# A change to a kernel

A Trainium2 kernel in Tile for eight cores. Each change is traced through the code before it is run; then its result is given, and at the end why.

## The inputs

From the reference program:

~~~python
D_MODEL = 1024
BATCH = 1
SEQ = 512
DEPTH = 1
LRU_HEADS = 8
LRU_BLOCK = D_MODEL // 8
D_LRU = LRU_HEADS * LRU_BLOCK
CONV_GROUPS = 4
D_CONV = CONV_GROUPS * (D_MODEL // 8)
D_MIX = D_LRU + D_CONV
D_IN = 2 * D_LRU + 3 * D_CONV
IN_SPLITS = (D_LRU, 2 * D_LRU, 2 * D_LRU + D_CONV, 2 * D_LRU + 2 * D_CONV)
LRU_CONV_W = 4
LRU_PADS = ((LRU_CONV_W - 1, 0), (0, LRU_CONV_W - 1))
LRU_C = 8.0
SHORT_CONV_W = 3
PEER_HEADS = 8
PEER_QDIM = 256
PEER_HALF = PEER_QDIM // 2
N_KEYS = 128
N_EXPERTS = N_KEYS * N_KEYS
PEER_TOPK = 16
PEER_CHUNK = 128
LN_EPS = 1e-5
RMS_EPS = 1e-6
ALPHA = (2.0 * DEPTH) ** 0.25
BETA = (8.0 * DEPTH) ** -0.25
kernel_name = "hymba_griffin_shortconv_peer_encoder_block"
_drawn_inputs = setup_float32
def setup_float32(seed: int = 0) -> dict:
    key = jax.random.key(0)
    ks = jax.random.split(key, 28)
    f32 = jnp.float32
    L = DEPTH
    def nrm(k, shape, scale):
        return jax.random.normal(k, shape, f32) * scale
    a0 = jax.random.uniform(ks[10], (L, 2, D_LRU), f32, minval=0.9, maxval=0.999)
    p = a0 ** (1.0 / LRU_C)
    lam = jnp.log(p) - jnp.log1p(-p)
    return {
        "x": nrm(ks[0], (BATCH, SEQ, D_MODEL), 1.0),
        "ln_emb_g": 1.0 + nrm(ks[1], (D_MODEL,), 0.02),
        "ln_emb_b": nrm(ks[2], (D_MODEL,), 0.02),
        "w_in": nrm(ks[3], (L, D_MODEL, D_IN), D_MODEL ** -0.5),
        "lru_conv_w": nrm(ks[4], (L, 2, LRU_CONV_W, D_LRU), LRU_CONV_W ** -0.5),
        "lru_conv_b": nrm(ks[5], (L, 2, D_LRU), 0.01),
        "lru_wa": nrm(ks[6], (L, 2, LRU_HEADS, LRU_BLOCK, LRU_BLOCK), LRU_BLOCK ** -0.5),
        "lru_ba": nrm(ks[7], (L, 2, D_LRU), 0.01),
        "lru_wx": nrm(ks[8], (L, 2, LRU_HEADS, LRU_BLOCK, LRU_BLOCK), LRU_BLOCK ** -0.5),
        "lru_bx": nrm(ks[9], (L, 2, D_LRU), 0.01),
        "lru_lambda": lam,
        "conv_w": nrm(ks[11], (L, SHORT_CONV_W, D_CONV), SHORT_CONV_W ** -0.5),
        "norm_lru_g": 1.0 + nrm(ks[12], (L, D_LRU), 0.02),
        "norm_conv_g": 1.0 + nrm(ks[13], (L, D_CONV), 0.02),
        "w_out": nrm(ks[14], (L, D_MIX, D_MODEL), BETA * D_MIX ** -0.5),
        "ln1_g": 1.0 + nrm(ks[15], (L, D_MODEL), 0.02),
        "ln1_b": nrm(ks[16], (L, D_MODEL), 0.02),
        "peer_wq": nrm(ks[17], (L, D_MODEL, PEER_HEADS * PEER_QDIM), D_MODEL ** -0.5),
        "peer_k1": nrm(ks[18], (L, N_KEYS, PEER_HALF), PEER_HALF ** -0.5),
        "peer_k2": nrm(ks[19], (L, N_KEYS, PEER_HALF), PEER_HALF ** -0.5),
        "peer_u": nrm(ks[20], (L, N_EXPERTS, D_MODEL), D_MODEL ** -0.5),
        "peer_v": nrm(ks[21], (L, N_EXPERTS, D_MODEL), BETA),
        "ln2_g": 1.0 + nrm(ks[22], (L, D_MODEL), 0.02),
        "ln2_b": nrm(ks[23], (L, D_MODEL), 0.02),
    }
def setup_float32(seed=0):
    import zlib
    import numpy as np
    out = dict(_drawn_inputs(seed))
    spreads = {}
    factors = {'lru_ba': 20.279, 'lru_bx': 6.741, 'norm_conv_g': 2.694, 'ln2_g': 7.967, 'ln2_b': 8.217}
    for name, (base, spread) in spreads.items():
        noise = np.random.default_rng([zlib.crc32(name.encode()), seed]).standard_normal(out[name].shape)
        drawn = base * np.exp(spread * noise) if base else spread * noise
        out[name] = __import__('jax').numpy.asarray(drawn.astype(out[name].dtype))
    for name, factor in factors.items():
        out[name] = (out[name] * factor).astype(out[name].dtype)
    return out
def setup_inputs():
    return {k: jnp.asarray(v).astype(jnp.bfloat16) for k, v in setup_float32(0).items()}
~~~

## The kernel

This version passes the check below. Parts that the changes do not touch are left out, as marked.

~~~python
from contextlib import ExitStack
import concourse.bass as bass
import concourse.tile as tile
from concourse import mybir
from concourse.masks import make_identity
AF = mybir.ActivationFunctionType
ALU = mybir.AluOpType
AX = mybir.AxisListType
F32 = mybir.dt.float32
BF = mybir.dt.bfloat16
I32 = mybir.dt.int32
U32 = mybir.dt.uint32
# ... lines 13 to 31 left out
def kernel(tc, ins, outs):
    nc = tc.nc
    out = outs[0]
    V, A, P, T = nc.vector, nc.scalar, nc.gpsimd, nc.tensor
    pid = nc.sync.partition_id()
    D = nc.sync.dma_start
    es = ExitStack()
    es.enter_context(tc.manual_schedule())
    P0 = es.enter_context(tc.sbuf_pool(name="p0", bufs=1))
    PS = es.enter_context(tc.psum_pool(name="ps", bufs=2))
    def mm(name):
        return PS.tile([128, 512], F32, name=name, tag="mm", bufs=4)
    def sm(name):
        return PS.tile([128, 512], F32, name=name, tag="sm", bufs=2)
    def tp(name, n=1024):
        return PS.tile([128, n], BF, name=name, tag="tp", bufs=2)
    identf = P0.tile([128, 128], F32, name="identf")
    identb = P0.tile([128, 128], BF, name="identb")
    onesf = P0.tile([128, 128], F32, name="onesf")
    onesb = P0.tile([128, 1], BF, name="onesb")
    mhalf = P0.tile([128, 8], F32, name="mhalf")
    sel64 = P0.tile([128, 64], BF, name="sel64")
    f64 = P0.tile([128, 64], F32, name="f64")
    f32_ = P0.tile([128, 32], F32, name="f32")
    f16 = P0.tile([128, 16], F32, name="f16")
    pair2 = P0.tile([128, 2, 64], F32, name="pair2")
    pair4 = P0.tile([128, 4, 32], F32, name="pair4")
    sel32 = P0.tile([128, 32], BF, name="sel32")
    iotaI = P0.tile([128, 128], I32, name="iotaI")
    iota16 = P0.tile([128, 16], BF, name="iota16")
    hmask = P0.tile([128, 2], BF, name="hmask")
    yr = P0.tile([128, 8, 64], BF, name="yr")
    ycr = P0.tile([64, 8, 64], BF, name="ycr")
    str_ = P0.tile([128, 8, 2], F32, name="str")
    H1T = P0.tile([128, 8, 8, 64], BF, name="H1T")
    UT = P0.tile([128, 16, 8, 128], BF, name="UT")
    h1 = P0.tile([128, 512], F32, name="h1")
    hT = P0.tile([128, 2, 8, 64], BF, name="hT")
    h1c = P0.tile([128, 4, 256], F32, name="h1c")
    g2 = P0.tile([128, 256], BF, name="g2")
    b2 = P0.tile([128, 256], BF, name="b2")
    kk = P0.tile([128, 2, 128], BF, name="kk")
    kT = P0.tile([128, 2, 128], BF, name="kT")
    rq = es.enter_context(tc.sbuf_pool(name="wqp", bufs=1, side="right"))
    wq = rq.tile([128, 8, 2048], BF, name="wq")
    wqf = wq[:].rearrange("p a c -> p (a c)")
    rs = ExitStack()
    W = rs.enter_context(tc.sbuf_pool(name="wp", bufs=1, side="right"))
    g1 = W.tile([128, 512], BF, name="g1")
    b1 = W.tile([128, 512], BF, name="b1")
    wol = W.tile([128, 8, 1024], BF, name="wol")
    woc = W.tile([64, 8, 1024], BF, name="woc")
    hres = W.tile([128, 512], F32, name="hres")
    e1 = ExitStack()
    E = e1.enter_context(tc.sbuf_pool(name="early", bufs=1))
    make_identity(nc, identf[:])
    V.tensor_copy(identb[:], identf[:])
    VG = E.tile([16, 128], BF, name="VG")
    VR = E.tile([21, 128], BF, name="VR")
    xt = E.tile([128, 4, 1024], BF, name="xt")
    win = E.tile([128, 8, 448], BF, name="win")
    wiv = ins["w_in"][0].rearrange("(a p) c -> p a c", p=128)
    def x_load(i):
        D(out=xt[:, i, :], in_=ins["x"][0, i * 128:(i + 1) * 128, :])
    D(out=VG[0:8, :], in_=ins["ln_emb_g"][:].rearrange("(r c) -> r c", r=8))
    D(out=VG[8:16, :], in_=ins["ln_emb_b"][:].rearrange("(r c) -> r c", r=8))
    x_load(0)
    x_load(1)
    D(out=win[:, :, 0:128], in_=wiv[:, :, bass.ds(pid * 128, 128)])
    x_load(2)
    x_load(3)
    V.memset(VR[:], 0.0)
    D(out=VR[0:8, :], in_=ins["lru_conv_w"][0].rearrange("d k c -> (d k) c"))
    for n, off in enumerate((2560, 3072)):
        D(out=win[:, :, 256 + n * 64:320 + n * 64], in_=wiv[:, :, bass.ds(pid * 64 + off, 64)])
    D(out=VR[8:10, :], in_=ins["lru_conv_b"][0])
    D(out=VR[10:12, :], in_=ins["lru_ba"][0])
    D(out=VR[12:14, :], in_=ins["lru_bx"][0])
    D(out=VR[14:16, :], in_=ins["lru_lambda"][0])
    D(out=VR[16:17, :], in_=ins["norm_lru_g"][:, :])
    D(out=VR[17:20, 0:64], in_=ins["conv_w"][0])
    D(out=VR[20:21, 0:64], in_=ins["norm_conv_g"][:, :])
    wa = E.tile([128, 2, 128], BF, name="wa")
    wx = E.tile([128, 2, 128], BF, name="wx")
    D(out=wa[:], in_=ins["lru_wa"][0].rearrange("d h i j -> i (d h) j"))
    D(out=wx[:], in_=ins["lru_wx"][0].rearrange("d h i j -> i (d h) j"))
    D(out=win[:, :, 128:256], in_=wiv[:, :, bass.ds(pid * 128 + 1024, 128)])
    D(out=win[:, :, 384:448], in_=wiv[:, :, bass.ds(pid * 64 + 2048, 64)])
# ... lines 120 to 126 stand in the diff
        D(out=un[j], in_=ins["peer_u"][0, j * 128:(j + 1) * 128, :])
    def u_tile(j, eng):
        ps = tp("ups")
        for dt in range(8):
            T.transpose(ps[:, dt * 128:(dt + 1) * 128], un[j][:, dt * 128:(dt + 1) * 128], identb[:])
        src = ps[:].rearrange("p (a b) -> p a b", a=8)
        if eng is A:
            A.copy(UT[:, j, :, :], src)
        else:
            V.tensor_copy(UT[:, j, :, :], src)
        if j % 2 and j < NW:
            q_load(j // 2, 0)
        if j == NW - 1:
            for dt in range(NW // 2, 8):
                q_load(dt, 0)
            for dt in range(8):
                q_load(dt, 1)
# ... lines 144 to 164 stand in the diff
        return t[:, dt, :].rearrange("p (g n c) -> p g n c", g=2, n=2)[:, :, n, :]
    def q_load(dt, n):
        D(out=q_cols(wq[:], dt, n), in_=q_cols(wqv, dt, n))
    V.memset(onesf[:], 1.0)
    V.memset(onesb[:], 1.0)
    V.memset(mhalf[:], -0.5)
    P.iota(iotaI[:], [[1, 128]], base=0, channel_multiplier=0)
    P.iota(iota16[:], [[1, 16]], base=0, channel_multiplier=0, allow_small_or_imprecise_dtypes=True)
    P.memset(h1c[:], 0.0)
    warm = P0.tile([128, 2], F32, name="warm")
    V.memset(warm[:], 1.0)
    A.activation(warm[:, 0:1], warm[:, 1:2], AF.Sqrt)
    V.tensor_tensor(f64[:], identf[:, 0:64], identf[:, 64:128], ALU.add)
    V.tensor_tensor(f32_[:], f64[:, 0:32], f64[:, 32:64], ALU.add)
    V.tensor_tensor(f16[:], f32_[:, 0:16], f32_[:, 16:32], ALU.add)
    V.tensor_copy(sel64[:], f64[:])
    V.memset(sel32[:], 0.0)
    V.tensor_copy(sel32[:, 0:16], f16[:])
    V.tensor_scalar(pair2[:], f64[:].unsqueeze(1).to_broadcast([128, 2, 64]), 0.5, None, ALU.mult)
    V.tensor_scalar(pair4[:], f32_[:].unsqueeze(1).to_broadcast([128, 4, 32]), 0.25, None, ALU.mult)
# ... lines 185 to 192 stand in the diff
    V.tensor_scalar(GB[:, :, 2], vps[:, 0:8], -1.0, None, ALU.mult)
    V.tensor_scalar(GB[:, :, 3], vps[:, 0:8], -1.0, None, ALU.mult)
    V.tensor_copy(GB[:, :, 4], vps[:, 8:16])
    V.tensor_copy(gb16[:], vps[:, 0:8])
    ones2 = E.tile([5, 128], BF, name="ones2")
    V.memset(ones2[:], 0.0)
    V.memset(ones2[0:2, :], 1.0)
    wg = E.tile([128, 8, 448], BF, name="wg")
    def wscale(c0, n):
        P.tensor_tensor(wg[:, :, c0:c0 + n], win[:, :, c0:c0 + n],
                        gb16[:].unsqueeze(2).to_broadcast([128, 8, n]), ALU.mult)
    wscale(0, 128)
    wscale(256, 128)
    mv = E.tile([128, 4, 2], F32, name="mv")
    xT = E.tile([128, 8, 512], BF, name="xT")
    for i in range(4):
        ps = tp("xps")
        for dt in range(8):
            T.transpose(ps[:, dt * 128:(dt + 1) * 128], xt[:, i, dt * 128:(dt + 1) * 128], identb[:])
        A.copy(xT[:, :, i * 128:(i + 1) * 128], ps[:].rearrange("p (a b) -> p a b", a=8))
        st = E.tile([128, 2, 6], F32, name="st", bufs=2)
# ... lines 214 to 219 stand in the diff
    A.activation(std[:], ve[:], AF.Sqrt)
    st5 = E.tile([128, 4, 5], BF, name="st5")
    V.tensor_copy(st5[:, :, 2], mv[:, :, 0])
    V.tensor_tensor(st5[:, :, 3], mv[:, :, 0], st5[:, :, 2], ALU.subtract)
    rstd = E.tile([128, 4], F32, name="rstd")
    V.reciprocal(rstd[:], std[:])
    V.tensor_copy(st5[:, :, 0], rstd[:])
    V.tensor_tensor(st5[:, :, 1], rstd[:], st5[:, :, 0], ALU.subtract)
    V.tensor_copy(st5[:, :, 4], std[:])
    CB = E.tile([5, 448], BF, name="CB")
    rowsb = E.tile([5, 512], BF, name="rowsb")
    Rb = E.tile([128, 512], F32, name="Rb")
    def cproj(c0, n):
        ps = sm("cps")
# ... lines 234 to 303 stand in the diff
    uu = th[:, 2:4, :]
    hh = a2
    pri = []
    for d in range(2):
        ps = mm("ri")
# ... lines 309 to 340 stand in the diff
    ys = E.tile([128, 8, 64], BF, name="ys")
    ysq = E.tile([128, 512], BF, name="ysq")
    V.tensor_tensor(yl[:], hh[:, 0, :], hh[:, 1, :], ALU.add)
    V.scalar_tensor_tensor(ys[:].rearrange("p a b -> p (a b)"), yl[:], col(16), gl[:], ALU.mult, ALU.mult)
    col1 = tc.collective(replica_groups=GROUPS, shared_outs=[yr[:], ycr[:], str_[:], H1T[:]], sems=4)
# ... lines 346 to 358 stand in the diff
        for j in range(8):
            T.matmul(o[:, 2 * j:2 * j + 1], ysq[:, j * 64:(j + 1) * 64], onesb[:], start=True, stop=True)
    for n in range(2):
        o = sps[n * 64:(n + 1) * 64, :]
        for j in range(8):
            T.matmul(o[:, 2 * j + 1:2 * j + 2], ycq[:, j * 64:(j + 1) * 64], onesb[0:64, :], start=True, stop=True)
    sts = E.tile([128, 8, 2], F32, name="sts")
    V.tensor_copy(sts[:], sps[:, 0:16].rearrange("p (a b) -> p a b", a=8))
    inc_s = cc.remote_dma_broadcast_einops(str_[:], sts[:], remote_sem=sst, rearrange="R p S f -> S p R f")
# ... lines 368 to 398 stand in the diff
    A.copy(kT[:], kps[:, 0:256].rearrange("p (a b) -> p a b", a=2))
    e1.close()
    L = es.enter_context(tc.sbuf_pool(name="late", bufs=1, reuse_waits="tile"))
    ACTT = L.tile([128, 16, 512], BF, name="ACTT")
# ... lines 403 to 410 stand in the diff
        for n in range(2):
            T.matmul(pc[n * 64:(n + 1) * 64, :], ycr[:, r, :], woc[:, r, n * 512:(n + 1) * 512], start=r == 0, stop=r == 7)
    for r in range(8):
        for n in range(2):
            T.matmul(pl[n * 64:(n + 1) * 64, :], yr[:, r, :], wol[:, r, n * 512:(n + 1) * 512], start=r == 0, stop=r == 7)
    st2 = W.tile([128, 2], F32, name="st2")
    V.tensor_reduce(st2[:], str_[:].rearrange("p r k -> p k r"), AX.X, ALU.add)
    V.tensor_scalar(st2[:, 0:1], st2[:, 0:1], 1.0 / 1024, 1e-6, ALU.mult, ALU.add)
    V.tensor_scalar(st2[:, 1:2], st2[:, 1:2], 1.0 / 512, 1e-6, ALU.mult, ALU.add)
# ... lines 420 to 434 stand in the diff
    V.scalar_tensor_tensor(hi[:], h1[:], rr, b1[:], ALU.mult, ALU.add)
    V.scalar_tensor_tensor(h1[:], h1[:], rr, b1[:], ALU.mult, ALU.add)
    V.tensor_tensor(lo[:], h1[:], hi[:], ALU.subtract)
    for w, src in enumerate((hi, lo)):
        ps = tp("hps")
        for k in range(4):
            T.transpose(ps[:, k * 128:(k + 1) * 128], src[:, k * 128:(k + 1) * 128], identb[:])
# ... lines 442 to 447 stand in the diff
    P.iota(iota[:], [[1, 128], [0, 16]], base=0, channel_multiplier=0, allow_small_or_imprecise_dtypes=True)
    for q in range(4):
        for ch in range(4):
            o = (q // 2) * 64 + ch * 16
            D(out=h1c[q * 32:q * 32 + 16, ch, :], in_=h1[o:o + 16, (q % 2) * 256:(q % 2) * 256 + 256])
    bcast(g2, ins["ln2_g"][0], 4)
    bcast(b2, ins["ln2_b"][0], 4)
    def v_load(q):
        A.dma_start(out=VV[:, q * 2:(q + 1) * 2, :],
                    in_=ins["peer_v"][0, q * 256:(q + 1) * 256, :].rearrange("(a p) d -> p a d", p=128))
    rs.close()
    M = es.enter_context(tc.sbuf_pool(name="mid", bufs=1, side="right", reuse_waits="tile"))
    Yr = M.tile([128, 4, 1024], BF, name="Yr")
    FIN = M.tile([128, 4, 8, 256], BF, name="FIN")
    qhi = M.tile([128, 1024], BF, name="qhi")
    qlo = M.tile([128, 1024], BF, name="qlo")
    S = M.tile([128, 8, 128], F32, name="S")
    vv = M.tile([128, 8, 16], F32, name="vv")
    ii = M.tile([128, 8, 16], I32, name="ii")
    i_f = M.tile([128, 8, 16], BF, name="i_f")
    cd = M.tile([128, 4, 112], F32, name="cd")
    tv = M.tile([128, 4, 16], F32, name="tv")
    def q_part(qp, b):
        h4, hf = b // 2, b % 2
# ... lines 472 to 479 stand in the diff
        s = slice(n * 512, (n + 1) * 512)
        A.copy(qhi[:, s], qp[:])
        V.tensor_tensor(qlo[:, s], qp[:], qhi[:, s], ALU.subtract)
    def scores(n):
        ps = mm("sc")
        for b in range(4):
            o = (n * 4 + b) * 128
            T.matmul(ps[:, b * 128:(b + 1) * 128], qhi[:, o:o + 128], kT[:, b % 2, :], start=True, stop=False)
            T.matmul(ps[:, b * 128:(b + 1) * 128], qlo[:, o:o + 128], kT[:, b % 2, :], start=False, stop=True)
        V.scalar_tensor_tensor(S[:, n * 4:(n + 1) * 4, :].bitcast(I32),
                               ps[:].rearrange("p (a b) -> p a b", a=4).bitcast(I32), -128,
                               iotaI[:].unsqueeze(1).to_broadcast([128, 4, 128]), ALU.bitwise_and, ALU.bitwise_or)
    def topk1(n):
        for b in range(n * 4, n * 4 + 4):
            V.max(vv[:, b, 0:8], S[:, b, :])
            V.match_replace(S[:, b, :], vv[:, b, 0:8], S[:, b, :], NEG)
            V.max(vv[:, b, 8:16], S[:, b, :])
    def topk2(n):
        hs = slice(n * 2, n * 2 + 2)
        v1, v2 = vv[:, n * 4:n * 4 + 4:2, :], vv[:, n * 4 + 1:n * 4 + 4:2, :]
        V.tensor_tensor(cd[:, hs, 0:64].rearrange("p h (a b) -> p h a b", a=4),
                        v1[:, :, 0:4].unsqueeze(3).to_broadcast([128, 2, 4, 16]),
                        v2.unsqueeze(2).to_broadcast([128, 2, 4, 16]), ALU.add)
        V.tensor_tensor(cd[:, hs, 64:112].rearrange("p h (a b) -> p h a b", a=12),
                        v1[:, :, 4:16].unsqueeze(3).to_broadcast([128, 2, 12, 4]),
                        v2[:, :, 0:4].unsqueeze(2).to_broadcast([128, 2, 12, 4]), ALU.add)
        V.scalar_tensor_tensor(cd[:, hs, :].bitcast(I32), cd[:, hs, :].bitcast(I32), -128,
                               iotaI[:, 0:112].unsqueeze(1).to_broadcast([128, 2, 112]),
                               ALU.bitwise_and, ALU.bitwise_or)
        for h in range(n * 2, n * 2 + 2):
            V.max(tv[:, h, 0:8], cd[:, h, :])
            V.match_replace(cd[:, h, :], tv[:, h, 0:8], cd[:, h, :], NEG)
            V.max(tv[:, h, 8:16], cd[:, h, :])
    qp = [mm("q0"), mm("q1")]
    for b in range(4):
        q_part(qp[0], b)
    q_split(qp[0], 0)
    q_part(qp[1], 4)
    q_part(qp[1], 5)
    scores(0)
    topk1(0)
    q_part(qp[1], 6)
    q_part(qp[1], 7)
    q_split(qp[1], 1)
    col2 = tc.collective(replica_groups=GROUPS, shared_outs=[Gr[:], Yr[:], FIN[:]], sems=12)
    cc = col2.__enter__()
    sems = cc.sems
    def act(j, parts=()):
        ps = mm("ac")
        for dt in range(8):
            T.matmul(ps[:].rearrange("p (r t) -> p r t", r=8), UT[:, j, dt, :], H1T[:, :, dt, :],
                     start=dt == 0, stop=dt == 7)
            if dt % 4 == 3 and len(parts) > dt // 4:
                parts[dt // 4]()
        A.activation(ACTT[:, j, :], ps[:], AF.Gelu)
    A.activation(warm[:, 0:1], warm[:, 1:2], AF.Gelu)
    act(0)
    for q in range(8):
        v_load(q)
    scores(1)
# ... lines 540 to 547 stand in the diff
    ex = M.tile([128, 4, 16], F32, name="ex")
    V.tensor_tensor(ex[:], tv[:], tv[:, :, 0:1].to_broadcast([128, 4, 16]), ALU.subtract)
    A.activation(ex[:], ex[:], AF.Exp)
    pos_ = M.tile([128, 64], I32, name="pos")
    pos = pos_[:]
    V.tensor_scalar(pos, tv[:].rearrange("p h k -> p (h k)").bitcast(I32), 127, None, ALU.bitwise_and)
    s4 = M.tile([128, 64], I32, name="s4")
    s2_ = M.tile([128, 64], I32, name="s2")
    am = M.tile([128, 64], BF, name="am")
    bm = M.tile([128, 64], I32, name="bm")
    bmf = M.tile([128, 64], BF, name="bmf")
    V.tensor_scalar(s4[:], pos, 4, None, ALU.arith_shift_right)
    V.tensor_scalar(s2_[:], pos, 2, None, ALU.arith_shift_right)
    V.scalar_tensor_tensor(am[:], s2_[:], -12.0, s4[:], ALU.add, ALU.max)
    V.tensor_scalar(bm[:], pos, 64.0, 12.0, ALU.is_lt, ALU.mult)
    V.scalar_tensor_tensor(bm[:], bm[:], 3, pos, ALU.bitwise_or, ALU.bitwise_and)
    V.tensor_copy(bmf[:], bm[:])
    for w, (src, off) in enumerate(((am, 0), (bmf, 1))):
        eq = S[:].rearrange("p b k -> p (b k)").bitcast(BF)[:, w * 1024:w * 1024 + 1024].rearrange(
            "p (h k a) -> p h k a", h=4, k=16)
        V.tensor_tensor(eq, src[:].rearrange("p (h k) -> p h k", h=4).unsqueeze(3).to_broadcast([128, 4, 16, 16]),
                        iota16[:].unsqueeze(1).unsqueeze(1).to_broadcast([128, 4, 16, 16]), ALU.is_equal)
        V.tensor_tensor(eq, eq, i_f[:, off::2, :].unsqueeze(2).to_broadcast([128, 4, 16, 16]), ALU.mult)
        with nc.allow_low_precision(reason="sum with a single nonzero term, an integer below 128"):
            V.tensor_reduce(val[:, w, :].rearrange("p (h k) -> p h k", h=4), eq, AX.X, ALU.add)
    zz = M.tile([128, 4], F32, name="zz")
    V.tensor_reduce(zz[:], ex[:], AX.X, ALU.add)
    V.reciprocal(zz[:], zz[:])
    V.tensor_tensor(val[:, 2, :].rearrange("p (h k) -> p h k", h=4), ex[:],
                    zz[:].unsqueeze(2).to_broadcast([128, 4, 16]), ALU.mult)
# ... lines 578 to 585 stand in the diff
    ID = M.tile([128, 3, 64], BF, name="ID")
    V.tensor_copy(ID[:], ips[:, 0:192].rearrange("p (a b) -> p a b", a=3))
    def wqv_(o):
        return wqf[:, o * 2048:(o + 1) * 2048]
    onehot = {}
    def hot(ch):
        o1 = wqv_(ch % 2).rearrange("p (i t) -> p i t", t=16)
        o2 = wqv_(2 + ch % 2).rearrange("p (i t) -> p i t", t=16)
        ts = slice(ch * 16, (ch + 1) * 16)
        def bc(q):
            return ID[:, q, ts].unsqueeze(1).to_broadcast([128, 128, 16])
        V.tensor_tensor(o1, iota[:], bc(0), ALU.is_equal)
        V.tensor_tensor(o2, iota[:], bc(1), ALU.is_equal)
        V.tensor_tensor(o1, o1, bc(2), ALU.mult)
        onehot[ch] = (o1, o2)
    def gate_part(ch, t4):
        def run():
            o1, o2 = onehot[ch]
            gs = wqv_(4 + ch % 2).rearrange("p (c i t) -> p c i t", c=8, i=16)
            ps = sm("gp")
            for t in range(4):
                tt = t4 * 4 + t
                T.matmul(ps[:, t * 128:(t + 1) * 128], o2[:, :, tt], o1[:, :, tt], start=True, stop=True)
            A.copy(gs[:, :, :, t4 * 4:t4 * 4 + 4].rearrange("p c i t -> p t (c i)"),
                   ps[:].rearrange("p (t c) -> p t c", t=4))
        return run
    def gsend(ch):
        gs = wqv_(4 + ch % 2).rearrange("p (c f) -> p c f", c=8)
        return cc.remote_dma_broadcast_einops(Gr[:, ch, :, :], gs, remote_sem=sems[ch], rearrange="R p S f -> S p R f")
    def gwait(ch, inc):
        cc.wait_inc(sems[ch], inc, acquire=[Gr[:, ch, :, :]])
    gas = {}
    def gact(ch, half):
        if half == 0:
            gas[ch] = wqv_(6 + ch % 2).rearrange("p (j r t) -> p j r t", j=16, r=8)
        js = slice(half * 8, half * 8 + 8)
        V.tensor_tensor(gas[ch][:, js], Gr[:, ch, :, :].rearrange("p r (j t) -> p j r t", j=16)[:, js],
# ... lines 623 to 649 stand in the diff
        for j in range(j0, j1):
            for n in range(2):
# ... lines 652 to 661 stand in the diff
        pf = sm("pf")
        for q in range(4):
            T.matmul(pf[q * 32:(q + 1) * 32, 0:256], sel32[:], Yr[:, ch, q * 256:(q + 1) * 256], start=True, stop=True)
        x2 = M.tile([128, 256], F32, name="x2", bufs=2)
        V.scalar_tensor_tensor(x2[:], h1c[:, ch, :], ALPHA, pf[:, 0:256], ALU.mult, ALU.add)
        x2t[ch] = (x2, ln_moments(M, x2[:], f"l2{ch}"))
    def ln2b(ch):
        x2, m = x2t[ch]
        mu, rr = ln_finish(M, m, pair4, f"l2{ch}")
        V.scalar_tensor_tensor(x2[:], x2[:], mu, g2[:], ALU.subtract, ALU.mult)
        fo = M.tile([128, 256], BF, name="fo", bufs=2)
        V.scalar_tensor_tensor(fo[:], x2[:], rr, b2[:], ALU.mult, ALU.add)
        fin_inc[ch] = cc.remote_dma_broadcast_einops(FIN[:, ch, :, :], fo[:], remote_sem=sems[8 + ch],
                                                     repeat="R p f -> S p R f")
    ov = out[0].rearrange("(r c t) (q d) -> c q t r d", r=8, c=4, q=4)
    def store(ch):
        cc.wait_inc(sems[8 + ch], fin_inc[ch], acquire=[FIN[:, ch, :, :]])
        for q in range(4):
# ... lines 680 to 696 stand in the diff
    cc.wait_inc(sems[7], yinc, acquire=[Yr[:, 3, :]])
    ln2a(3)
    ln2b(3)
    store(3)
    col2.__exit__(None, None, None)
    es.close()
~~~

## The check

Each version is built for the chip and then run in the instruction-level simulator with its race detector on. The run must end, and the outputs must be finite and agree with the reference within bounds. A version can fail by a data race, a semaphore race, a deadlock, NaN or inf, wrong values, a read of memory that it has not written, or a refusal by the build. The simulator fills memory that was never written with NaN and refuses most reads of bytes that still belong to an earlier tile. Tile gives a tile its slot at its first write; tiles of one tag take their slots in the order in which the code first writes them, while other ready work may be reordered; a deadlock over slots is found when the kernel is built.

## Change 1, to the kernel above

~~~diff
--- before.py
+++ after.py
@@ -120,7 +120,7 @@
     def bcast(t, ap, q):
         n = 1024 // q
         D(out=t[:], in_=ap.rearrange("(q c) -> q c", q=q).unsqueeze(1).to_broadcast([q, 128 // q, n]))
-    NW = 13
+    NW = 12
     un = [wqf[:, j * 1024:(j + 1) * 1024] for j in range(NW)]
     un += [P0.tile([128, 1024], BF, name=f"un{b}")[:] for b in range(16 - NW)]
     def u_load(j):
@@ -144,21 +144,21 @@
     xo = E.tile([128, 512], BF, name="xo")
     g0 = E.tile([128, 512], BF, name="g0")
     b0 = E.tile([128, 512], BF, name="b0")
-    for j in range(6):
-        u_load(j)
+    for n in range(2):
+        D(out=xo[n * 64:(n + 1) * 64, :], in_=ins["x"][0, bass.ds(pid * 64, 64), n * 512:(n + 1) * 512])
     D(out=kk[:, 0, :], in_=ins["peer_k1"][0])
     D(out=kk[:, 1, :], in_=ins["peer_k2"][0])
-    D(out=woc[:], in_=ins["w_out"][0, 1024:1536, :].rearrange("(r p) d -> p r d", p=64))
-    for n in range(2):
-        D(out=xo[n * 64:(n + 1) * 64, :], in_=ins["x"][0, bass.ds(pid * 64, 64), n * 512:(n + 1) * 512])
     bcast(g0, ins["ln_emb_g"][:], 2)
     bcast(b0, ins["ln_emb_b"][:], 2)
+    bcast(g1, ins["ln1_g"][0], 2)
+    bcast(b1, ins["ln1_b"][0], 2)
+    for j in range(5):
+        u_load(j)
+    D(out=woc[:], in_=ins["w_out"][0, 1024:1536, :].rearrange("(r p) d -> p r d", p=64))
     for n in range(2):
         D(out=wol[:, n * 4:(n + 1) * 4, :],
           in_=ins["w_out"][0, n * 512:(n + 1) * 512, :].rearrange("(r p) d -> p r d", p=128))
-    bcast(g1, ins["ln1_g"][0], 2)
-    bcast(b1, ins["ln1_b"][0], 2)
-    for j in range(6, 16):
+    for j in range(5, 16):
         u_load(j)
     wqv = ins["peer_wq"][0].rearrange("(a p) c -> p a c", p=128)
     def q_cols(t, dt, n):
@@ -185,8 +185,35 @@
     V.memset(hmask[:], 0.0)
     V.memset(hmask[0:64, 0:1], 1.0)
     V.memset(hmask[64:128, 1:2], 1.0)
+    def ln_moments(pool, src, name):
+        st = pool.tile([128, 6], F32, name=name + "s")
+        V.bn_stats(st[:], src)
+        m = pool.tile([128, 2], F32, name=name + "m")
+        V.bn_aggr(m[:], st[:])
+        V.scalar_tensor_tensor(m[:, 1:2], m[:, 0:1], m[:, 0:1], m[:, 1:2], ALU.mult, ALU.add)
+        return m
+    def ln_finish(pool, m, pair, name):
+        ps = sm(name + "p")
+        T.matmul(ps[:, 0:2], pair[:].rearrange("p a b -> p (a b)"), m[:], start=True, stop=True)
+        r = pool.tile([128, 4], F32, name=name + "r")
+        V.tensor_copy(r[:, 0:2], ps[:, 0:2])
+        V.scalar_tensor_tensor(r[:, 2:3], r[:, 0:1], r[:, 0:1], r[:, 1:2], ALU.mult, ALU.subtract)
+        V.tensor_scalar(r[:, 2:3], r[:, 2:3], -1.0, 1e-5, ALU.mult, ALU.add)
+        A.activation(r[:, 2:3], r[:, 2:3], AF.Sqrt)
+        V.reciprocal(r[:, 3:4], r[:, 2:3])
+        return r[:, 0:1], r[:, 3:4]
+    def ln_stats(pool, src, pair, name):
+        return ln_finish(pool, ln_moments(pool, src, name), pair, name)
+    zt = P0.tile([128, 512], BF, name="zt")
+    V.memset(zt[:], 0.0)
+    def busy(n):
+        ps = sm("busy")
+        for _ in range(n):
+            T.matmul(ps[:], identb[:], zt[:], start=True, stop=True)
+    busy(3)
     vps = tp("vps")
     T.transpose(vps[:, 0:16], VG[:], identb[0:16, 0:16])
+    busy(2)
     GB = E.tile([128, 8, 5], BF, name="GB")
     gb16 = E.tile([128, 8], BF, name="gb16")
     V.memset(GB[:], 0.0)
@@ -214,6 +241,8 @@
         for s in range(2):
             V.bn_stats(st[:, s, :], xt[:, i, s * 512:(s + 1) * 512])
         V.bn_aggr(mv[:, i, :], st[:])
+        if i == 1:
+            busy(6)
     ve = E.tile([128, 4], F32, name="ve")
     V.tensor_scalar(ve[:], mv[:, :, 1], 1e-5, None, ALU.add)
     std = E.tile([128, 4], F32, name="std")
@@ -234,70 +263,73 @@
         for dt in range(8):
             T.matmul(ps[0:5, 0:n], GB[:, dt, :], win[:, dt, c0:c0 + n], start=dt == 0, stop=dt == 7)
         A.copy(CB[:, c0:c0 + n], ps[0:5, 0:n])
-    def zbegin(c0, n, name):
+    def zmore(ps, c0, n, d0, d1=8):
+        for dt in range(d0, d1):
+            T.matmul(ps[0:n, :], wg[:, dt, c0:c0 + n], xT[:, dt, :], start=dt == 0, stop=False)
+    def zbegin(c0, n, name, d1=8):
         ps = mm(name)
-        for dt in range(8):
-            T.matmul(ps[0:n, :], wg[:, dt, c0:c0 + n], xT[:, dt, :], start=dt == 0, stop=False)
+        zmore(ps, c0, n, 0, d1)
         return ps
     def zend(ps, c0, n):
         T.matmul(ps[0:n, :], CB[:, c0:c0 + n], rowsb[:], start=False, stop=True)
         return ps
+    def col(i, n=128):
+        return VC[0:n, i:i + 1]
     cproj(0, 128)
+    vps2 = tp("vps2")
+    T.transpose(vps2[:, 0:21], VR[:], identb[0:21, 0:21])
     rps = tp("rps")
+    busy(3)
     for i in range(4):
         T.transpose(rps[0:5, i * 128:(i + 1) * 128], st5[:, i, :], identb[:])
-    V.tensor_copy(rowsb[:], rps[0:5, 0:512])
-    zx = zbegin(0, 128, "zx")
+    zx = zbegin(0, 128, "zx", 4)
     Rps = mm("Rps")
     T.matmul(Rps[:], ones2[:], rowsb[:], start=True, stop=True)
+    zmore(zx, 0, 128, 4)
     zend(zx, 0, 128)
-    A.copy(Rb[:], Rps[:])
-    vps2 = tp("vps2")
-    T.transpose(vps2[:, 0:21], VR[:], identb[0:21, 0:21])
+    cproj(128, 320)
     VC = E.tile([128, 21], F32, name="VC")
+    V.tensor_copy(rowsb[:], rps[0:5, 0:512])
     V.tensor_copy(VC[:], vps2[:, 0:21])
-    def col(i, n=128):
-        return VC[0:n, i:i + 1]
     hb = E.tile([128, 4], F32, name="hb")
     V.tensor_scalar(hb[:], VC[:, 10:14], 0.5, None, ALU.mult)
     dw = E.tile([128, 8, 128], BF, name="dw")
-    for k in range(8):
-        V.tensor_scalar(dw[:, k, :], identb[:], col(k), None, ALU.mult)
     spl = E.tile([128, 2], F32, name="spl")
     A.activation(spl[:], VC[:, 14:16], AF.Softplus, scale=-1.0)
     c4 = E.tile([128, 2], F32, name="c4")
+    A.copy(Rb[:], Rps[:])
+    A.activation(warm[:, 0:1], warm[:, 1:2], AF.Exp)
+    for k in range(8):
+        V.tensor_scalar(dw[:, k, :], identb[:], col(k), None, ALU.mult)
     xrp = E.tile([128, 518], BF, name="xrp")
     P.memset(xrp[:, 0:3], 0.0)
     P.memset(xrp[:, 515:518], 0.0)
     V.tensor_tensor(xrp[:, 3:515], zx[:], Rb[:], ALU.mult)
     V.tensor_scalar(c4[:], spl[:], -4.0, None, ALU.mult)
-    cproj(128, 320)
-    zcx = zend(zbegin(256, 128, "zcx"), 256, 128)
+    zcx = zbegin(256, 128, "zcx", 4)
     R2 = E.tile([64, 512], F32, name="R2")
     P.tensor_tensor(R2[:], Rb[0:64, :], Rb[0:64, :], ALU.mult)
     wscale(128, 128)
     wscale(384, 64)
-    A.activation(warm[:, 0:1], warm[:, 1:2], AF.Exp)
     scr = win[:].rearrange("p a b -> p (a b)").bitcast(F32)
     zcc = scr[0:64, 0:512]
     pp = scr[0:64, 512:1026]
     cvt = scr[0:64, 1030:1542]
+    P.memset(pp[:, 0:1], 0.0)
+    P.memset(pp[:, 513:514], 0.0)
+    m0 = ln_moments(E, xo[:], "l0")
     xc = E.tile([128, 2, 512], BF, name="xc")
+    pcv = []
     for d in range(2):
         ps = mm("cv")
         for k in range(4):
             o = k + 3 * d
             T.matmul(ps[:], dw[:, d * 4 + k, :], xrp[:, o:o + 512], start=k == 0, stop=k == 3)
-        if d == 0:
-            A.activation(xc[:, d, :], ps[:], AF.Identity, bias=col(8 + d))
-        else:
-            V.tensor_scalar(xc[:, d, :], ps[:], col(8 + d), None, ALU.add)
-    P.memset(pp[:, 0:1], 0.0)
-    P.memset(pp[:, 513:514], 0.0)
-    V.tensor_tensor(zcc, zcx[0:64, :], R2[:], ALU.mult)
-    V.tensor_tensor(pp[:, 1:513], zcx[64:128, :], zcc, ALU.mult)
-    V.tensor_scalar(cvt, pp[:, 0:512], col(17, 64), None, ALU.mult)
-    V.scalar_tensor_tensor(cvt, pp[:, 1:513], col(18, 64), cvt, ALU.mult, ALU.add)
+        pcv.append(ps)
+    A.activation(xc[:, 0, :], pcv[0][:], AF.Identity, bias=col(8))
+    V.tensor_scalar(xc[:, 1, :], pcv[1][:], col(9), None, ALU.add)
+    zmore(zcx, 256, 128, 4)
+    zend(zcx, 256, 128)
     th = xt[:].rearrange("p a b -> p (a b)").bitcast(F32).rearrange("p (k t) -> p k t", k=4)
     aa = E.tile([128, 2, 512], F32, name="aa")
     a2 = E.tile([128, 2, 512], F32, name="a2")
@@ -309,32 +341,39 @@
         T.matmul(ps[:], wa[:, d, :], xc[:, d, :], start=True, stop=True)
         A.activation(th[:, d, :], ps[:], AF.Tanh, scale=0.5, bias=hb[:, d:d + 1])
         A.activation(aa[:, d, :], th[:, d, :], AF.Exp, scale=c4[:, d:d + 1], bias=c4[:, d:d + 1])
+        if d == 0:
+            V.tensor_tensor(zcc, zcx[0:64, :], R2[:], ALU.mult)
+            V.tensor_tensor(pp[:, 1:513], zcx[64:128, :], zcc, ALU.mult)
+        V.scalar_tensor_tensor(a2[:, d, :], aa[:, d, :], -0.25, aa[:, d, :], ALU.mult, ALU.mult)
+        V.tensor_scalar(a2[:, d, :], a2[:, d, :], 0.25, 1e-30, ALU.add, ALU.max)
         ps = mm("ri")
         T.matmul(ps[:], wx[:, d, :], xc[:, d, :], start=True, stop=True)
         pri.append(ps)
     for d in range(2):
         A.activation(th[:, 2 + d, :], pri[d][:], AF.Tanh, scale=0.5, bias=hb[:, 2 + d:3 + d])
-    for d in range(2):
-        V.scalar_tensor_tensor(a2[:, d, :], aa[:, d, :], -0.25, aa[:, d, :], ALU.mult, ALU.mult)
-        V.tensor_scalar(a2[:, d, :], a2[:, d, :], 0.25, 1e-30, ALU.add, ALU.max)
+    cv2 = E.tile([64, 512], F32, name="cv2")
+    P.tensor_scalar(cvt, pp[:, 0:512], col(17, 64), None, ALU.mult)
+    for k in (1, 2):
+        P.tensor_scalar(cv2[:], pp[:, k:k + 512], col(17 + k, 64), None, ALU.mult)
+        P.tensor_tensor(cvt, cvt, cv2[:], ALU.add)
     for d in range(2):
         A.activation(a2[:, d, :], a2[:, d, :], AF.Sqrt)
+    mu0, rr0 = ln_finish(E, m0, pair2, "l0")
     zg_ = zend(zbegin(128, 128, "zg"), 128, 128)
     zcb = zend(zbegin(384, 64, "zcb"), 384, 64)
-    V.scalar_tensor_tensor(cvt, pp[:, 2:514], col(19, 64), cvt, ALU.mult, ALU.add)
+    zg = E.tile([128, 512], F32, name="zg")
     V.scalar_tensor_tensor(uu[:, 0, :], th[:, 2, :], 1.0, xc[:, 0, :], ALU.add, ALU.mult)
     V.scalar_tensor_tensor(uu[:, 1, :], th[:, 3, :], 1.0, xc[:, 1, :], ALU.add, ALU.mult)
-    zg = E.tile([128, 512], F32, name="zg")
+    V.tensor_tensor(uu[:, 0, :], uu[:, 0, :], a2[:, 0, :], ALU.mult)
+    V.tensor_tensor_scan(hh[:, 0, :], aa[:, 0, :], uu[:, 0, :], 0.0, ALU.mult, ALU.add)
     V.tensor_tensor(zg[:], zg_[:], Rb[:], ALU.mult)
     gl = zg
     A.activation(gl[:], zg[:], AF.Gelu_apprx_tanh)
+    V.tensor_tensor(uu[:, 1, :], uu[:, 1, :], a2[:, 1, :], ALU.mult)
+    V.tensor_tensor_scan(hh[:, 1, ::-1], aa[:, 1, ::-1], uu[:, 1, ::-1], 0.0, ALU.mult, ALU.add)
     u_tile(0, A)
     u_tile(1, A)
     u_tile(2, A)
-    V.tensor_tensor(uu[:, 0, :], uu[:, 0, :], a2[:, 0, :], ALU.mult)
-    V.tensor_tensor_scan(hh[:, 0, :], aa[:, 0, :], uu[:, 0, :], 0.0, ALU.mult, ALU.add)
-    V.tensor_tensor(uu[:, 1, :], uu[:, 1, :], a2[:, 1, :], ALU.mult)
-    V.tensor_tensor_scan(hh[:, 1, ::-1], aa[:, 1, ::-1], uu[:, 1, ::-1], 0.0, ALU.mult, ALU.add)
     ycs = E.tile([64, 8, 64], BF, name="ycs")
     ycq = E.tile([64, 512], BF, name="ycq")
     yl = E.tile([128, 512], F32, name="yl")
@@ -346,13 +385,14 @@
     cc = col1.__enter__()
     sy, sc_, sst, sh = cc.sems
     inc_y = cc.remote_dma_broadcast_einops(yr[:], ys[:], remote_sem=sy, rearrange="R p S f -> S p R f")
+    V.tensor_tensor(zcc, zcb[0:64, :], Rb[0:64, :], ALU.mult)
     V.tensor_tensor(yl[:], yl[:], gl[:], ALU.mult)
     A.activation(ysq[:], yl[:], AF.Square)
-    V.tensor_tensor(zcc, zcb[0:64, :], Rb[0:64, :], ALU.mult)
     V.scalar_tensor_tensor(ycs[:].rearrange("p a b -> p (a b)"), cvt, col(20, 64), zcc, ALU.mult, ALU.mult)
     inc_c = cc.remote_dma_broadcast_einops(ycr[:], ycs[:], remote_sem=sc_, rearrange="R p S f -> S p R f")
     V.tensor_tensor(cvt, cvt, zcc, ALU.mult)
     A.activation(ycq[:], cvt, AF.Square)
+    A.activation(warm[:, 0:1], warm[:, 1:2], AF.Sqrt)
     sps = sm("sps")
     for n in range(2):
         o = sps[n * 64:(n + 1) * 64, :]
@@ -368,31 +408,12 @@
     cc.wait_inc(sy, inc_y, acquire=[yr[:]])
     cc.wait_inc(sc_, inc_c, acquire=[ycr[:]])
     cc.wait_inc(sst, inc_s, acquire=[str_[:]])
-    def ln_moments(pool, src, name):
-        st = pool.tile([128, 6], F32, name=name + "s")
-        V.bn_stats(st[:], src)
-        m = pool.tile([128, 2], F32, name=name + "m")
-        V.bn_aggr(m[:], st[:])
-        V.scalar_tensor_tensor(m[:, 1:2], m[:, 0:1], m[:, 0:1], m[:, 1:2], ALU.mult, ALU.add)
-        return m
-    def ln_finish(pool, m, pair, name):
-        ps = sm(name + "p")
-        T.matmul(ps[:, 0:2], pair[:].rearrange("p a b -> p (a b)"), m[:], start=True, stop=True)
-        r = pool.tile([128, 4], F32, name=name + "r")
-        V.tensor_copy(r[:, 0:2], ps[:, 0:2])
-        V.scalar_tensor_tensor(r[:, 2:3], r[:, 0:1], r[:, 0:1], r[:, 1:2], ALU.mult, ALU.subtract)
-        V.tensor_scalar(r[:, 2:3], r[:, 2:3], -1.0, 1e-5, ALU.mult, ALU.add)
-        A.activation(r[:, 2:3], r[:, 2:3], AF.Sqrt)
-        V.reciprocal(r[:, 3:4], r[:, 2:3])
-        return r[:, 0:1], r[:, 3:4]
-    def ln_stats(pool, src, pair, name):
-        return ln_finish(pool, ln_moments(pool, src, name), pair, name)
     u_tile(3, A)
-    u_tile(4, A)
-    mu, rr = ln_stats(E, xo[:], pair2, "l0")
-    V.scalar_tensor_tensor(hres[:], xo[:], mu, g0[:], ALU.subtract, ALU.mult)
-    V.scalar_tensor_tensor(hres[:], hres[:], rr, b0[:], ALU.mult, ALU.add)
+    u_tile(4, V)
+    V.scalar_tensor_tensor(hres[:], xo[:], mu0, g0[:], ALU.subtract, ALU.mult)
+    V.scalar_tensor_tensor(hres[:], hres[:], rr0, b0[:], ALU.mult, ALU.add)
     V.tensor_scalar(hres[:], hres[:], ALPHA, None, ALU.mult)
+    u_tile(5, A)
     kps = tp("kps")
     for i in range(2):
         T.transpose(kps[:, i * 128:(i + 1) * 128], kk[:, i, :], identb[:])
@@ -403,8 +424,8 @@
     Gr = L.tile([128, 4, 8, 256], BF, name="Gr")
     VV = L.tile([128, 16, 1024], BF, name="VV")
     iota = L.tile([128, 128, 16], BF, name="iota")
-    for j in range(5, 10):
-        u_tile(j, V if j % 3 == 2 else A)
+    u_tile(6, V)
+    u_tile(7, A)
     pl = mm("pl")
     pc = mm("pc")
     for r in range(8):
@@ -420,15 +441,17 @@
     rms = W.tile([128, 2], F32, name="rms")
     A.activation(st2[:], st2[:], AF.Sqrt)
     V.reciprocal(rms[:], st2[:])
-    for j in range(10, 13):
-        u_tile(j, A)
     pre = W.tile([128, 512], F32, name="pre")
     V.scalar_tensor_tensor(pre[:], pc[:], rms[:, 1:2], hres[:], ALU.mult, ALU.add)
     V.scalar_tensor_tensor(pre[:], pl[:], rms[:, 0:1], pre[:], ALU.mult, ALU.add)
+    u_tile(8, A)
+    u_tile(9, A)
+    u_tile(10, A)
     mu, rr = ln_stats(W, pre[:], pair2, "l1")
+    u_tile(11, A)
+    u_tile(12, A)
     u_tile(13, A)
-    u_tile(14, A)
-    u_tile(15, A)
+    busy(2)
     V.scalar_tensor_tensor(h1[:], pre[:], mu, g1[:], ALU.subtract, ALU.mult)
     hi = W.tile([128, 512], BF, name="hi")
     lo = W.tile([128, 512], BF, name="lo")
@@ -442,6 +465,7 @@
         A.copy(hT[:, w, :, :].rearrange("p (n k) t -> p k n t", n=2),
                ps[:, 0:512].rearrange("p (k n t) -> p k n t", k=4, n=2))
         if w == 0:
+            busy(4)
             inc = cc.remote_dma_broadcast_einops(H1T[:], hT[:, 0, :, :], remote_sem=sh, repeat="R p a b -> S p R a b")
     cc.wait_inc(sh, inc, acquire=[H1T[:]])
     col1.__exit__(None, None, None)
@@ -472,8 +496,8 @@
         for hg in range(2):
             o = ((b % 4) * 2 + hg) * 64
             c = (hg * 4 + h4) * 256 + hf * 128
-            for dt in range(8):
-                for w in range(2):
+            for w in range(2):
+                for dt in range(8):
                     T.matmul(qp[:, o:o + 64], wq[:, dt, c:c + 128], hT[:, w, dt, :],
                              start=dt == 0 and w == 0, stop=dt == 7 and w == 1)
     def q_split(qp, n):
@@ -540,8 +564,10 @@
     topk2(0)
     topk1(1)
     topk2(1)
+    u_tile(14, A)
     for j in range(1, 6):
         act(j)
+    u_tile(15, A)
     V.tensor_scalar(ii[:], vv[:].bitcast(I32), 127, None, ALU.bitwise_and)
     V.tensor_copy(i_f[:], ii[:])
     val = M.tile([128, 3, 64], BF, name="val")
@@ -578,8 +604,8 @@
     pad = M.tile([128, 3, 2, 64], BF, name="pad")
     V.tensor_tensor(pad[:], val[:].unsqueeze(2).to_broadcast([128, 3, 2, 64]),
                     hmask[:].unsqueeze(1).unsqueeze(3).to_broadcast([128, 3, 2, 64]), ALU.mult)
-    act(6)
-    act(7)
+    for j in range(6, 10):
+        act(j)
     ips = sm("ips")
     for q in range(3):
         T.matmul(ips[:, q * 64:(q + 1) * 64], pad[:, q, :, :].rearrange("p a b -> p (a b)"), sel64[:], start=True, stop=True)
@@ -623,27 +649,20 @@
                         ACTT[:].rearrange("p j (r t) -> p j r t", r=8)[:, js, :, ch * 16:(ch + 1) * 16], ALU.mult)
     hot(0)
     hot(1)
-    act(8, [gate_part(0, 0), gate_part(0, 1)])
-    act(9, [gate_part(0, 2), gate_part(0, 3)])
+    act(10)
+    act(11)
+    act(12, [gate_part(0, 0), gate_part(0, 1)])
+    act(13, [gate_part(0, 2), gate_part(0, 3)])
     gi = [gsend(0)]
     hot(2)
-    act(10, [gate_part(1, 0), gate_part(1, 1)])
-    act(11, [gate_part(1, 2), gate_part(1, 3)])
+    act(14, [gate_part(1, 0), gate_part(1, 1)])
+    act(15, [gate_part(1, 2), gate_part(1, 3)])
     gi.append(gsend(1))
     gwait(0, gi[0])
     hot(3)
     gact(0, 0)
-    act(12, [gate_part(2, 0), gate_part(2, 1)])
-    act(13, [gate_part(2, 2), gate_part(2, 3)])
-    gi.append(gsend(2))
-    gwait(1, gi[1])
-    act(14, [gate_part(3, 0), gate_part(3, 1)])
-    act(15, [gate_part(3, 2), gate_part(3, 3)])
-    gi.append(gsend(3))
-    gwait(2, gi[2])
+    gact(0, 1)
     A.activation(warm[:, 0:1], warm[:, 1:2], AF.Sqrt)
-    gact(0, 1)
-    gwait(3, gi[3])
     fin_inc = {}
     def vpart(ch, py, j0, j1):
         ga = gas[ch]
@@ -652,10 +671,10 @@
                 T.matmul(py[n][:], ga[:, j, :, :].rearrange("p r t -> p (r t)"), VV[:, j, n * 512:(n + 1) * 512],
                          start=j == 0, stop=j == 15)
     def vsend(ch, py):
-        yo = M.tile([128, 1024], BF, name="yo", bufs=2)
+        yo = wqv_(ch % 2)[:, 0:1024]
         A.copy(yo[:, 0:512], py[0][:])
         V.tensor_copy(yo[:, 512:1024], py[1][:])
-        return cc.remote_dma_broadcast_einops(Yr[:, ch, :], yo[:], remote_sem=sems[4 + ch],
+        return cc.remote_dma_broadcast_einops(Yr[:, ch, :], yo, remote_sem=sems[4 + ch],
                                               rearrange="R (S p) f -> S (R p) f")
     x2t = {}
     def ln2a(ch):
@@ -680,17 +699,28 @@
             D(out=ov[ch, q], in_=FIN[q * 32:q * 32 + 16, ch, :, :])
     for ch in range(4):
         py = [mm("y0"), mm("y1")]
-        vpart(ch, py, 0, 5)
+        if ch == 0:
+            for k in range(2):
+                for t4 in range(4):
+                    vpart(ch, py, k * 4 + t4, k * 4 + t4 + 1)
+                    gate_part(2 + k, t4)()
+                gi.append(gsend(2 + k))
+                gwait(1 + k, gi[1 + k])
+            vpart(ch, py, 8, 10)
+        else:
+            vpart(ch, py, 0, 5)
         if ch > 0:
             cc.wait_inc(sems[3 + ch], yinc, acquire=[Yr[:, ch - 1, :]])
             ln2a(ch - 1)
-        vpart(ch, py, 5, 10)
         if ch > 0:
+            vpart(ch, py, 5, 10)
             ln2b(ch - 1)
         if ch < 3:
             gact(ch + 1, 0)
             gact(ch + 1, 1)
         vpart(ch, py, 10, 16)
+        if ch == 0:
+            gwait(3, gi[3])
         yinc = vsend(ch, py)
         if ch > 0:
             store(ch - 1)
~~~

### Trace

1. Hunks in order.
 - `NW` 13→12: twelve `un` views on `wqf`, four `un` tiles in P0.
 - Load order: `xo`, `kk`, `g0`, `b0`, `g1`, `b1` come earlier; `u_load(0..4)`, then `woc`, `wol`, then 5..15.
 - `ln_*` helpers move up; new `zt` (P0, 1024 bytes), `busy(n)` on tag `sm`; `busy(3)`, `busy(2)`, later `busy(6)`.
 - Projection block: `zmore`, split `zbegin`, `vps2` earlier, `rowsb` copy moved, `cproj(128, 320)` moved, `Rb` copy moved, `m0` added, `pcv` list.
 - Gate block: `a2` maths moved, `cv2` (2048 bytes in E), taps on Pool, `ln_finish(E, m0, ...)`, scans earlier.
 - Collective 1: `zcc` product earlier, Sqrt warm.
 - `u_tile` calls redistributed; `busy(2)`, `busy(4)`.
 - `q_part` loops swapped; `u_tile(14)`, `u_tile(15)` after `topk2(1)`; `act` calls redistributed.
 - Gates 2 and 3 move into `vpart` of chunk 0; `yo` becomes a view of `wqf`; `gwait(3)` moves.

2. `NW`: does `q_load` overwrite an `un` not yet transposed? `wq[:, dt, :]` holds 2048 columns, the bytes of `un[2*dt]` and `un[2*dt+1]`. At j=1, `q_load(0, 0)` follows the transposes of 0 and 1; at j=11, dt=5 follows 10 and 11. Then the loop from `NW // 2` = 6 loads dt 6, 7, which no `un` covers, and the second halves of 0..7. All twelve views are transposed by then, and `u_tile` runs in order 0..13 before `q_part`. Tiles 12..15 use P0 storage. Closed by `if j == NW - 1`.

3. Space. Late phase with W still open, padded to 32 bytes: P0 about 66,144 (UT 32768, H1T 8192, four `un` 8192, `zt` 1024, the rest), L 69,632, `wq` 32,768, W about 41,120. The sum is 209,664 against about 208 KiB, which fits by about 3 KiB. The early phase has E near 65,700 in place of L and is smaller. No refusal is seen here, apart from anything in lines 13 to 31, which are left out.

4. `busy`: `T.matmul(ps[:], identb[:], zt[:], ...)` fills one bank of 512 fp32. `zt` is cleared by `V.memset(zt[:], 0.0)` before the first call, and `identb` by `V.tensor_copy(identb[:], identf[:])`. Nobody reads the result, and tag `sm` has two slots, so each tile frees after its matmuls. No stall.

5. Projection block, followed in code order. PE issues:
 `cproj(0, 128)`; transpose into `vps2`; `busy(3)`; four transposes into `rps[0:5, ...]`; `zbegin(0, 128, "zx", 4)` with dt 0..3; then
 `T.matmul(Rps[:], ones2[:], rowsb[:], start=True, stop=True)`;
 `zmore(zx, 0, 128, 4)`; `zend(zx, 0, 128)`, which is `T.matmul(ps[0:n, :], CB[:, c0:c0 + n], rowsb[:], ...)`; `cproj(128, 320)`.
 Question: who writes `rowsb` before the `Rps` matmul? Its allocation is `rowsb = E.tile([5, 512], BF, name="rowsb")`. The only write is `V.tensor_copy(rowsb[:], rps[0:5, 0:512])`. In the removed text it stood directly after the four transposes. In the new text it stands after `cproj(128, 320)` and `VC = E.tile(...)`, two reads too late.

6. Could another line cover it? Everything from the allocation through the reads is printed: `Rb`, `cproj`, `zmore`, `zbegin`, `zend`, `col`. None writes `rowsb`, no memset covers it, and no other name views it.
 Could dependency tracking move the copy ahead? Tracking follows the order of the code: a read before a write becomes write-after-read, so the Vector copy waits for the two matmuls, never the reverse. Reordering of ready work cannot reverse that edge.
 So the `Rps` matmul reads 5 partitions by 1024 bytes that `rowsb` never received. A tile gets its slot at its first write, so at this read it has no written slot at all. The read is of unwritten or foreign memory on every schedule. Left to run, it would carry NaN through `Rps` into `Rb` and `xrp`, but the read itself comes first.

7. Is it instead a deadlock? The PE read waits on no copy; the copy waits on PE and on `rps`, already produced. No cycle follows. `vps2` and `rps` fill the two `tp` slots and both are released by Vector copies before `u_tile(0)` needs one.

8. Accumulation in `zx`: dt=0 has `start`, dt 4..7 and `zend` do not, and `Rps` between them is another `mm` tile, so another bank. The Trainium skill's PSUM page says `first_mm` clears only the bank of its output, so `zx` keeps its partial sums. `zcx` is also interrupted, by the `cv` matmuls in other tiles.

9. `mm` slots: `zx` 0, `Rps` 1, `zcx` 2, `cv` 3, `cv` 1 (after `Rb`), first `ri` 0 (after `xrp` reads `zx`), `pri[0]` one that an `xc` read freed. `zcx` is read out by the two Vector products under `if d == 0`, which stand before that `mm("ri")`. Then for d=1 the other slot freed by the `xc` reads, and one freed by the first `ri`'s Tanh or by those two products. No cycle.

10. Overlays on `win`: `pp` and `zcc` are written after `cproj(128, 320)` and both `wscale` calls in code order, so those reads of `win` come first. `P.tensor_scalar` on `cvt` and `cv2` uses SBUF only, so Pool meets no PSUM. `cv2` is written before `P.tensor_tensor` reads it.

11. `mu0, rr0` live in E and are read by `hres` before `e1.close()`. `m0` reads `xo`, loaded in the earlier hunk. `g0`, `b0` are loaded too. These close.

12. Tail. `act(14)` and `act(15)` follow `u_tile(14)` and `u_tile(15)`. `gate_part(2 + k, t4)` reads `onehot[2]` and `[3]`, made by `hot(2)`, `hot(3)`. `yo = wqv_(ch % 2)[:, 0:1024]` overlays `o1` of `hot(2)`, whose last readers, the chunk-2 gate matmuls, stand before `vsend(0)`. At ch=2 that region is rewritten after the wait on `sems[4]`, at ch=1. `gsend(2)` and `gsend(3)` use `sems[2]`, `sems[3]`, each waited once (`gwait(2)` in the k=1 trip, `gwait(3)` before `vsend(0)`). But `gact(1, ...)` runs after `gwait(1)`, and `gact(3)` comes after `gwait(3)`. Nothing further is found.

13. Weighing: one fault is certain on every schedule, the `Rps` matmul reading `rowsb` before its only write. It is met early, before any collective. Wrong or NaN values would only be its consequence. A stop on reading never-written memory is forecast.

Verdict before the run: it reads memory that it has not written, or goes out of bounds (chance of passing: 3 in 100).

### Result

The version read memory that it had not written, or went out of bounds.

~~~text
concourse.bass_interp.WorkerFailure: Worker process crashed during simulation: 1 (exit code 1), 2 (exit code 1), 3 (exit code 1), 4 (exit code 1), 5 (exit code 1), 6 (exit code 1), 7 (exit code 1), 8 (exit code 1)
Worker 1 raised RuntimeError: Attempt to read data for sbuf tensor rowsb_335 (id: 69) accessed memory that's uninitialized
(The other workers' errors are in this exception's `raised`, and on stderr.)
~~~

## Trying a fix

Steps 5 and 6 of the trace found this fault: worker 1's message names `rowsb_335` (id: 69), the tile `rowsb` that the `Rps` matmul reads before its only write. The repair must put that copy between the four `rps` transposes and that matmul.

~~~diff
--- before.py
+++ after.py
@@ -283,4 +283,5 @@
     for i in range(4):
         T.transpose(rps[0:5, i * 128:(i + 1) * 128], st5[:, i, :], identb[:])
+    V.tensor_copy(rowsb[:], rps[0:5, 0:512])
     zx = zbegin(0, 128, "zx", 4)
     Rps = mm("Rps")
@@ -290,5 +291,4 @@
     cproj(128, 320)
     VC = E.tile([128, 21], F32, name="VC")
-    V.tensor_copy(rowsb[:], rps[0:5, 0:512])
     V.tensor_copy(VC[:], vps2[:, 0:21])
     hb = E.tile([128, 4], F32, name="hb")
~~~

All 5 partitions and 512 columns of `rowsb` are then written before the `Rps` matmul and `zend` read them. No tile is added, and the copy waits only on transposes already issued, so space and slots stay as they were. Walking the other moved reads, `Rb`, `VC`, `dw`, `CB`, `cv2`, `mu0`, `UT` and the later gates, finds each written first. A fault in the untried later phases, hidden by this early stop, is the remaining risk. Chance of passing: 88 in 100.

The patched version passed the check.

The run confirms that writing `rowsb` ahead of both reads lets the whole check pass, with the rest of the change in place; nothing was run on a chip. It is a cure: the two matmuls now take copied data. Nothing of the copy's place among the Vector instructions is given up: the lines between its two places hold none. Between `zbegin(0, 128, "zx", 4)` and the `Rps` matmul would have done too, by the code, but that placing was not run.

## Why change 1 failed

The deciding rule is the check's: SBUF bytes must be written before they are read. Tile takes its dependencies from code order, so it cannot supply a write that the code places later. In the kernel before change 1 the copy directly followed the four transposes, ahead of both reads.

A chip would be harmed too (not run): the matmuls would take whatever bytes lie in that SBUF range, so `Rb` and the `zx` correction would be wrong.

The trace in hindsight. Steps 5 and 6 decided it.

Step 12 is right that at ch=2 the `yo` region is rewritten after the count on `sems[4]`, but that does not make the rewrite safe. `cc.wait_inc(sems[3 + ch], ...)` only declares a count; it holds the `pf` matmuls that read `Yr[:, 0, :]`, and the rewrite follows because it needs chunk-2 matmuls queued behind them. The semaphore counts arrivals at this core, not the reads of its source by its sends to the others. Keeping the rewrite behind those reads falls to Tile's tracking of `wq`, and the patched version passed with it.

Step 3 leaves out the phase with `M`. Its printed tiles come to at least 42,656 bytes against 41,120 for `W`, so 211,200 against about 208 KiB.

The patched version keeps the `yo` view, the tags and the allocations, so their doubts are settled as far as the check goes. The trace named no second fault, and the run showed none.

To carry over. When a change moves reads or writes of a tile, check for each read that writes covering all the bytes it takes still stand above it in the code, because Tile turns a later write into one that waits for the read.
